# A change to a kernel

A Trainium2 kernel in Tile. Each change is traced through the code before it is run; then its result is given, and at the end why.

## The inputs

From the reference program:

~~~python
D_MODEL = 1024
BATCH = 1
SEQ = 512
DEPTH = 1
DEC_BATCH = 1
DEC_SEQ = 512
PAST_LEN = 128
MIX_WIDTH = D_MODEL
RET_WIDTH = MIX_WIDTH // 2
SSM_WIDTH = MIX_WIDTH - RET_WIDTH
RET_HEADS = 4
RET_HEAD_DIM = RET_WIDTH // RET_HEADS
RET_CHUNK = 128
ROPE_BASE = 10000.0
SSM_GROUP = 16
SSM_GROUPS = SSM_WIDTH // SSM_GROUP
SSM_STATE = 64
DT_MIN = 1e-3
DT_MAX = 1e-1
D_FF = 2816
CONV_WIDTH = 3
EPS = 1e-6
IN_WIDTH = 4 * RET_WIDTH + SSM_WIDTH
kernel_name = "hybrid_retention_s5_encoder"
_drawn_inputs = setup_inputs
def setup_inputs(seed: int = 0) -> dict:
    key = jax.random.key(seed)
    ks = jax.random.split(key, 24)
    f32 = jnp.float32
    nrm = lambda k, s, sc: jax.random.normal(k, s, f32) * sc
    n_idx = jnp.arange(SSM_STATE, dtype=f32)
    sdir = (DEPTH, 2, SSM_GROUPS)
    return {
        "x_prompt": jax.random.normal(ks[0], (BATCH, SEQ, D_MODEL), f32),
        "x_sample": jax.random.normal(ks[1], (DEC_BATCH, DEC_SEQ, D_MODEL), f32),
        "norm_mix": 1.0 + nrm(ks[2], (DEPTH, D_MODEL), 0.02),
        "w_in": nrm(ks[3], (DEPTH, D_MODEL, IN_WIDTH), D_MODEL ** -0.5),
        "ret_gn_gain": 1.0 + nrm(ks[4], (DEPTH, RET_WIDTH), 0.02),
        "s5_lambda_re": -0.5 + nrm(ks[5], sdir + (SSM_STATE,), 0.01),
        "s5_lambda_im": math.pi * n_idx + nrm(ks[6], sdir + (SSM_STATE,), 0.01),
        "s5_log_dt": jax.random.uniform(ks[7], sdir, f32, math.log(DT_MIN), math.log(DT_MAX)),
        "s5_B_re": nrm(ks[8], sdir + (SSM_STATE, SSM_GROUP), (2 * SSM_GROUP) ** -0.5),
        "s5_B_im": nrm(ks[9], sdir + (SSM_STATE, SSM_GROUP), (2 * SSM_GROUP) ** -0.5),
        "s5_C_re": nrm(ks[10], sdir + (SSM_GROUP, SSM_STATE), SSM_STATE ** -0.5),
        "s5_C_im": nrm(ks[11], sdir + (SSM_GROUP, SSM_STATE), SSM_STATE ** -0.5),
        "s5_D": nrm(ks[12], (DEPTH, SSM_WIDTH), 1.0),
        "s5_glu_w": nrm(ks[13], (DEPTH, SSM_WIDTH, SSM_WIDTH), SSM_WIDTH ** -0.5),
        "s5_glu_b": nrm(ks[14], (DEPTH, SSM_WIDTH), 0.01),
        "w_out": nrm(ks[15], (DEPTH, MIX_WIDTH, D_MODEL), MIX_WIDTH ** -0.5),
        "norm_ffn": 1.0 + nrm(ks[16], (DEPTH, D_MODEL), 0.02),
        "w_up": nrm(ks[17], (DEPTH, D_MODEL, 2 * D_FF), D_MODEL ** -0.5),
        "conv_w": nrm(ks[18], (DEPTH, CONV_WIDTH, 2 * D_FF), CONV_WIDTH ** -0.5),
        "conv_b": nrm(ks[19], (DEPTH, 2 * D_FF), 0.01),
        "w_down": nrm(ks[20], (DEPTH, D_FF, D_MODEL), D_FF ** -0.5),
        "norm_final": 1.0 + nrm(ks[21], (D_MODEL,), 0.02),
    }
def setup_inputs(seed=0):
    import zlib
    import numpy as np
    out = dict(_drawn_inputs(seed))
    spreads = {}
    factors = {'norm_mix': 2.988,
     'ret_gn_gain': 6.801,
     's5_lambda_re': 200.0,
     's5_C_im': 110.152,
     's5_glu_b': 189.086,
     'norm_ffn': 10.848,
     'conv_b': 21.665,
     'norm_final': 20.689,
     's5_lambda_im': 39.32,
     's5_log_dt': 40.664,
     's5_B_re': 55.352,
     's5_B_im': 52.728,
     's5_C_re': 64.0}
    for name, (base, spread) in spreads.items():
        noise = np.random.default_rng([zlib.crc32(name.encode()), seed]).standard_normal(out[name].shape)
        drawn = base * np.exp(spread * noise) if base else spread * noise
        out[name] = __import__('jax').numpy.asarray(drawn.astype(out[name].dtype))
    for name, factor in factors.items():
        out[name] = (out[name] * factor).astype(out[name].dtype)
    return out
~~~

## The kernel

This version passes the check below. Parts that the changes do not touch are left out, as marked.

~~~python
import math
from contextlib import ExitStack
import numpy as np
import concourse.bass as bass
import concourse.tile as tile
from concourse import mybir
from concourse._compat import with_exitstack
F32 = mybir.dt.float32
F32R = mybir.dt.float32r
I32 = mybir.dt.int32
AF = mybir.ActivationFunctionType
ALU = mybir.AluOpType
PSUM = bass.MemoryType.PSUM
DRAM = bass.MemoryType.DRAM
P = 128
NK = 8
NT = 1024
NH = 4
NG = 32
NF = 22
EPS = 1e-6
SX = 64
XD = 2 * NG * SX
RSQRT_MAGIC = 1597463007.0
RND = 12582912.0
# ... lines 26 to 31 left out
INV_PI = 0.3183098861837907
def with_free(ap, offset, dims):
    return bass.AP(tensor=ap.tensor, offset=ap.offset + offset, ap=[list(ap.ap[0])] + [list(d) for d in dims])
@with_exitstack
def trunk_kernel(ctx: ExitStack, tc: tile.TileContext, xT, w_in, w_out, w_up, w_dn, w_glu, vec, s5p, s5d, cst, gain, outT):
    nc = tc.nc
    V, A, G, T = nc.vector, nc.scalar, nc.gpsimd, nc.tensor
    cp = ctx.enter_context(tc.tile_pool(name="cp", bufs=1))
    wp = ctx.enter_context(tc.tile_pool(name="wp", bufs=2))
    gp = ctx.enter_context(tc.tile_pool(name="gp", bufs=GSLOTS))
    pp = ctx.enter_context(tc.tile_pool(name="pp", bufs=1, space=PSUM))
    dp = ctx.enter_context(tc.tile_pool(name="dp", bufs=1, space=DRAM))
    ctx.enter_context(tc.manual_schedule(engines={mybir.EngineType.PE}))
    def slot(dt, name):
        return gp.tile([P, NT], dt, tag="g", name=name)
    def bank(tag, name):
        return pp.tile([P, 512], F32, tag="pb", name=name, bufs=8)
    def mm(out, lhsT, rhs, start, stop):
        T.matmul(out, lhsT, rhs, start=start, stop=stop, skip_group_check=True)
    def mm3(out, aH, aL, bH, bL, start, stop):
        mm(out, aH, bH, start, False)
        mm(out, aH, bL, False, False)
        mm(out, aL, bH, False, stop)
    def tt(out, a, b, op, eng=None):
        (eng or V).tensor_tensor(out=out, in0=a, in1=b, op=op)
    def ts(out, a, s1, op0, s2=None, op1=None):
        if s2 is None:
            V.tensor_scalar(out=out, in0=a, scalar1=s1, scalar2=None, op0=op0)
        else:
            V.tensor_scalar(out=out, in0=a, scalar1=s1, scalar2=s2, op0=op0, op1=op1)
    def stt(out, a, s, b, op0, op1):
        V.scalar_tensor_tensor(out=out, in0=a, scalar=s, in1=b, op0=op0, op1=op1)
    def act(out, a, func=AF.Copy, **kw):
        A.activation(out=out, in_=a, func=func, **kw)
    def hs(h, n=P):
        return slice(h * n, (h + 1) * n)
    def wsplit(raw, name, low=None, alloc=None):
        wH = alloc(F32R, f"{name}_H") if alloc else wp.tile([P, NT], F32R, tag="wH", name=f"{name}_H")
        wL = alloc(F32R, f"{name}_L") if alloc else wp.tile([P, NT], F32R, tag="wL", name=f"{name}_L")
        act(wH, raw)
        tt(wL, raw, wH[:, :].bitcast(F32), ALU.subtract, low or G)
        return wH, wL
    def wload(src, name):
        raw = wp.tile([P, NT], F32, tag="raw", name=f"{name}_r")
        nc.sync.dma_start(out=raw, in_=src)
        return raw
    def wchunk(src, name, low=None, alloc=None):
        return wsplit(wload(src, name), name, low, alloc)
    def rsqrt(dst, src, scale, tmp=None, v=None, t=None):
        if tmp is not None:
            v = tmp.tile(list(dst.shape), F32, tag="rs_v", name="rs_v", bufs=2)[:, :]
            t = tmp.tile(list(dst.shape), F32, tag="rs_t", name="rs_t", bufs=2)[:, :]
        ts(v, src, scale, ALU.mult, EPS, ALU.add)
        ts(dst.bitcast(I32), v.bitcast(I32), -0.5, ALU.mult, RSQRT_MAGIC, ALU.add)
        for _ in range(3):
            tt(t, dst, dst, ALU.mult)
            stt(t, t, -0.5, v, ALU.mult, ALU.mult)
            stt(dst, t, 1.5, dst, ALU.add, ALU.mult)
    vecs = cp.tile([P, VEC_COLS], F32, name="vecs")
    ident = cp.tile([P, P], F32, name="ident")
    ones = cp.tile([P, P], F32, name="ones")
    A.dma_start(out=vecs, in_=vec)
    V.memset(ones, 1.0)
    first_act = cp.tile([P, 1], F32, name="first_act")
    act(first_act, ones[:, 0:1])
    gmix, gffn, gfin = vecs[:, 0:8], vecs[:, 8:16], vecs[:, 16:24]
    glub = vecs[:, 24:28]
    cw = vecs[:, 28:28 + 132].rearrange("p (j f) -> p j f", j=3)
    cb = vecs[:, 160:204]
    hglub = cp.tile([P, 4], F32, name="hglub")
    rr = cp.tile([P, 16], F32, name="rr")
    hr = cp.tile([P, 8], F32, name="hr")
    gains = cp.tile([P, 512], F32, name="gains")
    v_sp = dp.tile([4, P, 2, 512], F32, name="v_sp")
    g_sp = dp.tile([4, P, 2, 512], F32, name="g_sp")
    z_sp = dp.tile([16, NG, 240], F32, name="z_sp")
    c_sp = dp.tile([2, 4, P, 8, P], F32, name="c_sp")
    s5 = ExitStack()
    s1 = s5.enter_context(tc.tile_pool(name="s1", bufs=1))
    early = ExitStack()
    pq = early.enter_context(tc.tile_pool(name="pq", bufs=1))
    xH, xL = [], []
    sqs = slot(F32, "sqs")
    xraw = {}
    def load_x(kf):
        raw = pq.tile([P, NT], F32, tag="xraw", name=f"x{kf}_r", bufs=4)
        nc.sync.dma_start(out=raw, in_=xT[kf])
        xraw[kf] = raw
    def split_x(kf):
        raw = xraw[kf]
        h, lo_ = slot(F32R, f"x{kf}_H"), slot(F32R, f"x{kf}_L")
        act(h, raw, scale=gmix[:, kf:kf + 1])
        stt(lo_, raw, gmix[:, kf:kf + 1], h[:, :].bitcast(F32), ALU.mult, ALU.subtract)
        xH.append(h)
        xL.append(lo_)
    def square_x(kf):
        raw = xraw.pop(kf)
        if kf == 0:
            act(sqs, raw, AF.Square)
        else:
            sq = pq.tile([P, NT], F32, tag="sq", name=f"sq{kf}", bufs=2)
            act(sq, raw, AF.Square)
            tt(sqs, sqs, sq, ALU.add, G)
    def x_block(t, kind, b):
        if kind == "u":
            return t[:, :].rearrange("p (s i) -> p s i", i=8)[:, :, b]
        return t[:, hs(b)]
    wi, wg = {}, {}
    def need_w(j, part):
        if j == 10:
            if 0 not in wg:
                wg[0] = wchunk(w_glu[0], "wg0")
        elif (j, part) not in wi:
            wi[j, part] = wchunk(w_in[2 * j + part], f"wi{j}_{part}", V if j == 0 else None)
    def project(j, kind, evac, hook=None):
        banks = [bank("pm", f"pj{j}_{b}") for b in range(4)]
        for kf in range(NK):
            if hook:
                hook(kf)
            if kf == 0:
                need_w(j, 0)
                need_w(j, 1)
            if kf == 4:
                need_w(j + 1, 0)
            wH, wL = wi[j, kf // 4]
            cs = hs(kf % 4, 256)
            for b in range(8):
                out = banks[b // 2][:, hs(b % 2, 256)]
                mm3(out, x_block(xH[kf], kind, b), x_block(xL[kf], kind, b), wH[:, cs], wL[:, cs],
                    kf == 0 and b % 2 == 0, kf == NK - 1)
            yield 2.62
        del wi[j, 0], wi[j, 1]
        if j < 9:
            need_w(j + 1, 1)
        for b in range(8):
            evac(b, banks[b // 2][:, hs(b % 2, 256)])
            if b % 2:
                yield 0.0
    u_all = []
    def evac_u(hh):
        def f(i, ps):
            if i == 0:
                u_all.extend(slot(F32, f"u_all{2 * hh + n}") for n in range(2))
            if i % 2 or hh == 0:
                for n in range(2):
                    act(u_all[2 * hh + n][:, :].rearrange("p (g i c) -> p g i c", g=8, i=8)[:, :, 7 - i, :],
                        ps[:, hs(n)].rearrange("p (g c) -> p g c", g=8), scale=rr[:, i:i + 1])
            else:
                for n in range(2):
                    ts(u_all[2 * hh + n][:, :].rearrange("p (g i c) -> p g i c", g=8, i=8)[:, :, 7 - i, :],
                       ps[:, hs(n)].rearrange("p (g c) -> p g c", g=8), rr[:, i:i + 1], ALU.mult)
        return f
    def spill(dst, t, b, hh):
        for m in range(2):
            nc.sync.dma_start(out=dst[b // 2 - 1 + m, :, :, hs(hh, 256)],
                              in_=t[:, hs(m, 512)].rearrange("p (b f) -> p b f", b=2))
    def evac_v(hh):
        stage = [None]
        def f(b, ps):
            if b % 4 == 0:
                stage[0] = slot(F32, f"vst{hh}{b}")
            act(stage[0][:, hs(b % 4, 256)], ps, scale=rr[:, 8 + b:9 + b])
            if b % 4 == 3:
                spill(v_sp, stage[0], b, hh)
        return f
    def evac_g(hh):
        stage = [None, None]
        def f(b, ps):
            if b % 4 == 0:
                stage[0], stage[1] = slot(F32, f"gst{hh}{b}"), slot(F32, f"gth{hh}{b}")
            t, th_ = stage[0][:, hs(b % 4, 256)], stage[1][:, hs(b % 4, 256)]
            act(th_, ps, AF.Tanh, scale=hr[:, b:b + 1])
            stt(t, ps, hr[:, b:b + 1], gains[:, hs(hh, 256)], ALU.mult, ALU.mult)
            stt(t, th_, 1.0, t, ALU.add, ALU.mult)
            if b % 4 == 3:
                spill(g_sp, stage[0], b, hh)
        return f
    rot = {}
    rpool = []
    def evac_rot(kind, hh):
        def f(b, ps):
            rp, trigr = rpool
            if (kind, b) not in rot:
                rot[kind, b] = rp.tile([P, 512], F32, tag="rot", name=f"rot_{kind}{b}", bufs=17)
            t1 = rp.tile([P, 256], F32, tag="rt1", name=f"rt1_{kind}{b}{hh}", bufs=2)
            t2 = rp.tile([P, 256], F32, tag="rt2", name=f"rt2_{kind}{b}{hh}", bufs=2)
            swp = with_free(ps, 64, [[128, 2], [-64, 2], [1, 64]])
            cc = with_free(trigr[:, b, 0:64], 0, [[0, 4], [1, 64]])
            ss = with_free(trigr[:, b, 64:192], 0, [[0, 2], [64, 2], [1, 64]])
            tt(t1[:, :].rearrange("p (h d) -> p h d", h=4), ps.rearrange("p (h d) -> p h d", h=4), cc, ALU.mult)
            tt(t2[:, :].rearrange("p (h x d) -> p h x d", h=2, x=2), swp, ss, ALU.mult)
            tt(rot[kind, b][:, hs(hh, 256)], t1[:, :], t2[:, :], ALU.add, G)
        return f
    NS = 2 * NG
    NJ = 9
# ... lines 227 to 229 left out
    def s5_params():
        par = pq.tile([P, 3 * NS], F32, name="par")
        A.dma_start(out=par, in_=s5p[:, 0:3 * NS])
        bst = []
        def load_bc():
            for j, n in enumerate(("b_re", "b_im", "c_re", "c_im")):
                bst.append(slot(F32, n))
                nc.sync.dma_start(out=bst[j], in_=s5p[:, 3 * NS + j * NT:3 * NS + (j + 1) * NT])
        def sm(name):
            return pq.tile([P, NS], F32, tag=name, name=name)
        def horner(out, x, coefs):
            ts(out, x, coefs[0], ALU.mult)
            yield
            for c in coefs[1:]:
                stt(out, out, c, x, ALU.add, ALU.mult)
                yield
        def nearest(out, x, m):
            ts(out, x, m, ALU.mult)
            yield
            ts(out, out, RND, ALU.add)
            yield
            ts(out, out, RND, ALU.subtract)
            yield
        def exp_parts(x, hi_, kf, r, e):
            ts(x, x, -87.0, ALU.max, hi_, ALU.min)
            yield
            yield from nearest(kf, x, LOG2E)
            stt(r, kf, -LN2_HI, x, ALU.mult, ALU.add)
            yield
            stt(r, kf, -LN2_LO, r, ALU.mult, ALU.add)
            yield
            yield from horner(e, r, [1.0 / 5040, 1.0 / 720, 1.0 / 120, 1.0 / 24, 1.0 / 6, 0.5, 1.0])
        def pow2(p, k):
            ts(p, k, 127.0, ALU.add, 8388608.0, ALU.mult)
            return p[:, :].bitcast(F32)
        def both(*gens):
            gens = list(gens)
            while gens:
                for g in list(gens):
                    try:
                        next(g)
                    except StopIteration:
                        gens.remove(g)
                    else:
                        yield
        lre, lim, ldt = par[:, 0:NS], par[:, NS:2 * NS], par[:, 2 * NS:3 * NS]
        kf, r, e = sm("kf"), sm("r"), sm("e")
        qi = pq.tile([P, NS], I32, name="qi")
# ... lines 278 to 292 left out
        def magnitude():
            yield from exp_parts(xr, 0.0, kf, r, e)
            q3 = pow2(qi, kf)
            yield
            tt(em1, e, q3, ALU.mult)
            yield
            ts(k2, q3, 1.0, ALU.subtract)
            yield
            tt(mag, em1, q3, ALU.add)
            yield
            tt(em1, em1, k2, ALU.add)
            yield
# ... lines 305 to 325 left out
        def denominator():
            tt(den, lre, lre, ALU.mult)
            yield
            tt(t0, lim, lim, ALU.mult)
            yield
            tt(den, den, t0, ALU.add)
            yield
            V.reciprocal(out=den, in_=den)
            yield
        yield from both(angle(), magnitude(), denominator())
        load_bc()
        PR = pq.tile([P, NJ, NS], F32, name="PR")
        PI = pq.tile([P, NJ, NS], F32, name="PI")
        tq = pq.tile([P, 4, NS], F32, name="tq")
        tq2 = pq.tile([P, 4, NS], F32, name="tq2")
# ... lines 341 to 384 left out
        Vp = s1.tile([P, NS, NJ], F32, name="Vp")
        Wp = s1.tile([P, NS, NJ], F32, name="Wp")
        for d in range(2):
            gs = slice(d * NG, (d + 1) * NG)
            def src(x, rows):
                a = x[rows, :, gs]
                if d == 0:
                    return with_free(a, 0, [[1, NG], [NS, NJ]])
                return with_free(a, (NJ - 1) * NS, [[1, NG], [-NS, NJ]])
# ... lines 394 to 397 left out
        a8r = s1.tile([P, NS, 2], F32, name="a8r")
        a8i = s1.tile([P, NS, 2], F32, name="a8i")
# ... lines 400 to 405 left out
        def as3(t):
            return t[:, :].rearrange("p (g c) -> p g c", c=16)
# ... lines 408 to 417 left out
    def s5_main():
        Vp, Wp, bbr, bbi, c_re, c_im = (s5t[n] for n in ("Vp", "Wp", "bbr", "bbi", "c_re", "c_im"))
        sp = s5.enter_context(tc.tile_pool(name="sp", bufs=1))
        bcat = sp.tile([P, NT + 16], F32, name="bcat")
# ... lines 422 to 424 left out
        Dd = sp.tile([P, 128], F32, name="Dd")
        nc.sync.dma_start(out=Dd, in_=s5d)
        X = sp.tile([P, 2 * XD], F32, name="X")
# ... lines 428 to 430 left out
        def powers(coef_a, coef_b, gd0, j0, nj, name, eng):
            out = sp.tile([P, 4, nj, 16], F32, tag=f"pw{nj}", name=name, bufs=4)
            tmp = sp.tile([P, 4, nj, 16], F32, tag=f"pt{nj}", name=name + "t", bufs=1)
            o, t = out[:, :, :, :], tmp[:, :, :, :]
            ca, cb_ = (with_free(c[:, gd0 * 16:gd0 * 16 + 1], 0, [[16, 4], [0, nj], [1, 16]]) for c in (coef_a, coef_b))
            va, vb = (with_free(v[:, gd0, j0:j0 + 1], 0, [[NJ, 4], [1, nj], [0, 16]]) for v in (Vp, Wp))
            tt(o, ca, va, ALU.mult, eng)
            tt(t, cb_, vb, ALU.mult, eng)
            tt(o, o, t, ALU.add, eng)
            return out
        U = []
        def u_transposes():
            for n in range(8):
                if n % 2 == 0:
                    U.append(slot(F32, f"U{n // 2}"))
                ps = bank("ps", f"pu{n}")
                for j in range(4):
                    T.transpose(ps[:, hs(j)], u_all[n // 2][:, (n % 2) * 512 + j * P:(n % 2) * 512 + (j + 1) * P], ident)
                act(U[n // 2][:, hs(n % 2, 512)], ps)
                yield
        def Ug(g):
            return U[g // 8][:, hs(g % 8)]
        def s_pieces():
            pcs = [(d, n) for n in range(8) for d in range(2)]
            bp, ls = {}, {}
            def tr(k):
                d, n = pcs[k]
                pt = bank("ps", f"pbt{d}{n}")
                for j in range(4):
                    T.transpose(pt[:, hs(j)], bp[k][:, j, :, :].rearrange("p a b -> p (a b)"), ident)
                ls[k] = sp.tile([P, 512], F32, tag="ls", name=f"ls{d}{n}", bufs=2)
                act(ls[k], pt)
            def sm_(k):
                d, n = pcs[k]
                px = bank("ps", f"px{d}{n}")
                for j in range(4):
                    mm(px[:, hs(j)], ls[k][:, hs(j)], Ug(4 * n + j), j == 0, True)
                act(Xv[:, d, 4 * n:4 * n + 4, :, (1 - d):(64 - d)],
                    px[:, :].rearrange("p (g s k) -> p g s k", g=4, s=2)[:, :, :, d:63 + d])
# ... lines 470 to 478 left out
        def scan():
            def xs(rows, f, b):
                a = X[rows, f:f + 1]
                return with_free(a, 0, [[XD + b - f, 2], [SX, NS]])
            full = slice(0, P)
            ar, ai = (x[:, :, :].rearrange("p (d g) s -> p d (g s)", d=2) for x in (s5t["a8r"], s5t["a8i"]))
            for s in range(1, 63):
                t1 = sp.tile([P, 2, NS], F32, tag="t1", name=f"t1_{s}", bufs=2)
                t2 = sp.tile([P, 2, NS], F32, tag="t2", name=f"t2_{s}", bufs=2)
# ... lines 488 to 493 left out
        def taps():
            for b in range(4):
                cpw = {}
                for n in range(2):
# ... lines 498 to 503 left out
                    if n == 0:
                        pz = bank("ps", f"pz{b}")
                    for j in range(4):
                        g = 8 * b + 4 * n + j
                        q_, x_ = (g % 8) // 2, g % 2
                        rows = slice(32 * q_, 32 * q_ + 32)
                        mm(pz[rows, x_ * 240:x_ * 240 + 128], bcat[:, 512 + g * 16:512 + g * 16 + 32],
                           cpw[n, 1][:, j, 1:9, :].rearrange("p a b -> p (a b)"), x_ == 0, False)
                        mm(pz[rows, x_ * 240 + 112:x_ * 240 + 240], bcat[:, g * 16:g * 16 + 32],
                           cpw[n, 0][:, j, 0:8, :].rearrange("p a b -> p (a b)"), False, True)
                Z = sp.tile([P, 480], F32, tag="z", name=f"Z{b}", bufs=1)
                act(Z, pz[:, 0:480])
# ... lines 516 to 521 left out
        def y_load(n):
            toep = slot(F32, f"toep{n}")
            for i in range(8):
                nc.sync.dma_start(out=toep[16 * i:16 * i + 16, :].rearrange("p (g w) -> p g w", g=8),
                                  in_=z_sp[:, 8 * n:8 * n + 8, 16 * i:16 * i + 128])
            cl = []
            for d in range(2):
                t = slot(F32, f"cy{d}{n}")
                nc.sync.dma_start(out=t[:, :].rearrange("p (g w) -> p g w", g=8), in_=c_sp[d, n])
                cl.append(t)
            s5t["y", n] = toep, cl
        def y_out():
            prev = None
            def transposes(n, ysb):
                yt = slot(F32, f"yT{n}")
                for m in range(2):
                    pt = bank("ps", f"pyt{n}{m}")
                    for j in range(4):
                        T.transpose(pt[:, hs(j)], ysb[:, hs(4 * m + j)], ident)
                    V.tensor_copy(out=yt[:, :].rearrange("p (s i) -> p i s", i=8)[:, 4 * m:4 * m + 4, :],
                                  in_=pt[:, :].rearrange("p (i s) -> p i s", i=4))
                yT.append(yt)
            for n in range(4):
                toep, cl = s5t.pop(("y", n))
# ... lines 546 to 548 left out
                for m in range(2):
                    py = bank("ps", f"py{n}{m}")
                    for j in range(4):
                        g = 8 * n + 4 * m + j
                        out = py[:, hs(j)]
                        mm(out, Ug(g), toep[:, hs(4 * m + j)], j == 0, False)
                        for d in range(2):
                            mm(out, Xv[:, d, g, :, :].rearrange("p s k -> p (s k)"), cl[d][:, hs(4 * m + j)], False, d == 1)
                    act(ysb[:, :].rearrange("p (i g c) -> p g i c", g=8, i=8)[:, 4 * m:4 * m + 4],
                        py[:, :].rearrange("p (g i c) -> p g i c", g=4, i=8), AF.Gelu_apprx_tanh)
                    yield
                if prev:
                    transposes(*prev)
                prev = (n, ysb)
            yield
            transposes(*prev)
        return u_transposes, s_pieces, scan, taps, y_load, y_out
    clock = [0.0]
    def main_stream():
        def first(kf):
            if kf + 4 < NK:
                load_x(kf + 4)
            if kf + 1 < NK:
                split_x(kf + 1)
            if kf < NK - 1:
                square_x(kf)
            if kf == NK - 2:
                square_x(NK - 1)
        warm = bank("ps", "warm")
        for _ in range(T_WARM):
            mm(warm[:, 0:P], ones, ones, True, True)
        raw0 = wp.tile([P, NT], F32, tag="raw", name="wi0_0_r")
        nc.sync.dma_start(out=raw0[:, 0:256], in_=w_in[0, :, 0:256])
        load_x(0)
        nc.sync.dma_start(out=raw0[:, 256:NT], in_=w_in[0, :, 256:NT])
        for kf in range(1, 4):
            load_x(kf)
        w0 = [wp.tile([P, NT], F32R, tag="w" + n, name="wi0_0_" + n) for n in "HL"]
        def first_w(c):
            act(w0[0][:, c], raw0[:, c])
            tt(w0[1][:, c], raw0[:, c], w0[0][:, c].bitcast(F32), ALU.subtract)
        first_w(slice(0, 256))
        split_x(0)
        first_w(slice(256, NT))
        wi[0, 0] = w0
        g0_ = project(0, "u", evac_u(0), hook=first)
        for kf in range(NK - 1):
            yield next(g0_)
        pr = bank("ps", "pr")
        for i in range(8):
            mm(pr[:, i:i + 1], x_block(sqs, "u", i), ones[:, 0:1], i == 0, True)
            mm(pr[:, 8 + i:9 + i], x_block(sqs, "c", i), ones[:, 0:1], False, True)
        rsqrt(rr[:, :], pr[:, 0:16], 1.0 / NT, cp)
        ts(hr, rr[:, 8:16], 0.5, ALU.mult)
        yield from g0_
        u_done.append(0)
        yield from project(1, "u", evac_u(1))
        u_done.append(1)
        for hh in range(2):
            yield from project(2 + hh, "c", evac_g(hh))
        for hh in range(2):
            yield from project(4 + hh, "c", evac_v(hh))
        yield from project(6, "c", lambda b, ps: pend.append((b, ps)))
    pend = []
    def s5_stream():
        yield 0.0
        A.dma_start(out=ident, in_=cst[:, 0:P])
        ts(hglub, glub, 0.5, ALU.mult)
        t = 0.0
        for _ in s5_params():
            t += T_PAR
            yield t
        A.dma_start(out=gains, in_=gain)
        early.close()
        u_tr, s_p, scan, taps, y_load, y_out = s5_main()
        gens, sps = u_tr(), s_p()
        streams.append((max(t, clock[0]), taps_stream(taps)))
        k = 0
        for half, t0 in ((0, T_U0), (1, T_U1)):
            t = max(t, t0)
            while half not in u_done:
                yield t
                t = clock[0] + 0.1
            for _ in range(4):
                next(gens)
                clock[0] += 0.44
                t += 0.5
                yield t
            while k < (11 if half == 0 else 19):
                next(sps)
                clock[0] += 1.3
                k += 1
# ... lines 641 to 643 left out
        for _ in scan():
            t += T_SC
            yield t
        while not taps_done:
# ... lines 648 to 651 left out
        for _ in y_out():
            clock[0] += 3.0
            t += T_Y
            yield t
    taps_done, u_done = [], []
    def taps_stream(taps):
        t = clock[0]
        for _ in taps():
            t += T_TC
            yield t
        taps_done.append(1)
    streams = [(0.0, s5_stream())]
    todo = main_stream()
    more = True
    while more or streams:
        if more:
            cost = next(todo, None)
            if cost is None:
                more = False
            else:
                clock[0] += cost
        while True:
            due = [x for x in streams if not more or x[0] <= clock[0]]
            if not due:
                break
            it = min(due, key=lambda x: x[0])
            streams.remove(it)
            nt = next(it[1], None)
            if nt is not None:
                streams.append((nt, it[1]))
    s5.close()
    ret = ExitStack()
    rp = ret.enter_context(tc.tile_pool(name="rp", bufs=1))
    trig = slot(F32, "trig")
    nc.sync.dma_start(out=trig[:, 0:768], in_=cst[:, 128:896])
    trigr = rp.tile([P, 8, 192], F32, name="trigr")
    for b in range(8):
        ts(trigr[:, b, :], trig[:, hs(b % 4, 192)], rr[:, 8 + b:9 + b], ALU.mult)
    dmask = rp.tile([P, 512], F32, name="dmask")
    xi = slot(F32, "xi")
    zt_ = rp.tile([P, 12], F32, name="zt_")
# ... lines 693 to 695 left out
    def hview(t):
        return t.rearrange("p (h n) -> p h n", h=NH)
    def bh(cols):
        return with_free(cols, 0, [[1, NH], [0, P]])
    def rtile(tag, bufs, name, dt=F32):
        return rp.tile([P, 512], dt, tag=tag, name=name, bufs=bufs)
    ev = evac_rot("k", 0)
    for b, ps in pend:
        ev(b, ps)
    vch, Rst = {}, {}
    def load_v(s):
        for c2 in range(2):
            vt = slot(F32, f"vt{s}{c2}")
            nc.sync.dma_start(out=vt, in_=v_sp[2 * s + c2].rearrange("p b f -> p (b f)"))
            vch[s, 2 * c2], vch[s, 2 * c2 + 1] = vt[:, 0:512], vt[:, 512:1024]
    def kv_states(s):
        if True:
            Rs = [slot(F32, f"R{s}{n}") for n in range(3)]
            prev = {}
            for n in range(3):
                for tag, zc, order in (("f", 0, [0, 1, 2, 3]), ("b", 4, [3, 2, 1, 0])):
# ... lines 717 to 719 left out
                    if n:
                        dec = rtile("misc", 2, f"dec{tag}{s}{c}")
                        tt(hview(dec[:, :]), hview(prev[tag]), bh(zt_[:, 8:12]), ALU.mult, G)
                    yield
                    pk = bank("ps", f"pk{tag}{s}{c}")
                    for h in range(NH):
                        mm(pk[:, hs(h)], kz[:, hs(h)], vch[s, c][:, hs(h)], h == 0, True)
# ... lines 727 to 733 left out
        yield
    def run(*gens):
        for g in gens:
            for _ in g:
                pass
    catH, catL = [None] * 8, [None] * 8
    yH, yL = [], []
    def glu_split(n):
        if True:
            h_, l_ = slot(F32R, f"y{n}_H"), slot(F32R, f"y{n}_L")
            act(h_, yT[n])
            tt(l_, yT[n][:, :], h_[:, :].bitcast(F32), ALU.subtract, G if n % 2 else V)
            yH.append(h_)
            yL.append(l_)
# ... lines 748 to 752 left out
        wH, wL = wg[o // 2]
        oo = o % 2
        catH[4 + o], catL[4 + o] = slot(F32R, f"cat{4 + o}_H"), slot(F32R, f"cat{4 + o}_L")
        for hf in range(2):
# ... lines 757 to 766 left out
    wo, pwo = {}, {}
# ... lines 768 to 771 left out
    for kf, _ in enumerate(project(9, "c", evac_rot("q", 1))):
# ... lines 773 to 779 left out
        for j, kind in enumerate("qk"):
# ... lines 781 to 793 left out
    def stage_b(b):
        qk_t, qf, qb = rt[b]
        pst = bank("ps", f"pst{b}")
        for h in range(NH):
            mm(pst[:, hs(h)], qk_t[1][:, hs(h)], qk_t[0][:, hs(h)], h == 0, True)
        st = rtile("st", 2, f"st{b}")
        tt(st[:, :], pst[:, :], dmask[:, :], ALU.mult)
        rt[b] = st, qf, qb
    osb, ssq, rsq, gts = {}, {}, {}, {}
    def stage_c(b):
        s, c = divmod(b, 4)
        st, qf, qb = rt.pop(b)
        if b % 2 == 0:
            ssq[b // 2] = rp.tile([P, 8], F32, tag="ss", name=f"ss{b}", bufs=2)
        osb[b] = rtile("rot", 17, f"osb{b}")
        gts[b] = rtile("rot", 17, f"gt{b}")
        nc.sync.dma_start(out=gts[b], in_=g_sp[b // 2][:, b % 2, :])
        po = bank("ps", f"po{b}")
        for h in range(NH):
            mm(po[:, hs(h)], st[:, hs(h)], vch[s, c][:, hs(h)], h == 0, False)
            if qf is not None:
                mm(po[:, hs(h)], qf[:, hs(h)], Rst[s, "f", c][:, hs(h)], False, qb is None)
            if qb is not None:
                mm(po[:, hs(h)], qb[:, hs(h)], Rst[s, "b", c][:, hs(h)], False, True)
        oc = osb[b]
        V.tensor_copy(out=oc, in_=po)
        junk = rtile("misc", 2, f"junk{b}")
        for h in range(NH):
            act(junk[:, hs(h)], po[:, hs(h)], AF.Square, accum_out=ssq[b // 2][:, 4 * (b % 2) + h:4 * (b % 2) + h + 1])
    def stage_d(s):
        rsq[s] = rp.tile([P, 8], F32, tag="rs", name=f"rs{s}", bufs=2)
        rsqrt(rsq[s][:, :], ssq[s][:, :], 1.0 / P, rp)
    def stage_e(b):
        s, c = divmod(b, 4)
        oc = osb[b]
        gt = gts[b]
        if b % 2:
            for h in range(NH):
                act(oc[:, hs(h)], oc[:, hs(h)], scale=rsq[b // 2][:, 4 * (b % 2) + h:4 * (b % 2) + h + 1])
            tt(oc, oc[:, :], gt[:, :], ALU.mult, G)
            return
        for h in range(NH):
            stt(oc[:, hs(h)], oc[:, hs(h)], rsq[b // 2][:, 4 * (b % 2) + h:4 * (b % 2) + h + 1], gt[:, hs(h)], ALU.mult, ALU.mult)
    def stage_f(b):
        oc = osb[b]
        pt = bank("pm", f"prt{b}")
        for h in range(NH):
            T.transpose(pt[:, hs(h)], oc[:, hs(h)], ident)
        for h in range(NH):
            act(catH[h][:, hs(b)], pt[:, hs(h)])
            tt(catL[h][:, hs(b)], pt[:, hs(h)], catH[h][:, hs(b)].bitcast(F32), ALU.subtract)
# ... lines 845 to 850 left out
    def out_mm(o, kbs):
        wH, wL = wo[o]
        for hf in range(2):
            fs = hs(hf, 512)
            if (o, hf) not in pwo:
                pwo[o, hf] = bank("pm", f"pw{o}{hf}")
            for kb in kbs:
                mm3(pwo[o, hf], wH[:, hs(kb)], wL[:, hs(kb)], catH[kb][:, fs], catL[kb][:, fs], kb == 4, kb == 3)
    for step in range(9):
        if step < 8:
            stage_a(step)
        if 0 <= step - 1 < 8:
            stage_b(step - 1)
        next(kvs, None)
        if step > 1:
            stage_c(step - 2)
            next(kvs, None)
        if step in (3, 5, 7):
            stage_d(step // 2 - 1)
            stage_e(step - 3)
            stage_e(step - 2)
        if step in (5, 6, 7, 8):
            stage_f(step - 5)
    wo[1] = wchunk(w_out[1], "wo1")
    stage_c(7)
    stage_d(3)
# ... lines 877 to 884 left out
    ret.close()
    g2 = ctx.enter_context(tc.tile_pool(name="g2", bufs=G2SLOTS))
    def slot2(dt, name):
        return g2.tile([P, NT], dt, tag="g2", name=name)
    acc, x2H, x2L = [], [], []
    def token_rsqrt(sq, name, hf):
        pr = bank("ps", f"pr{name}{hf}")
        for i in range(4):
            mm(pr[:, i:i + 1], sq[:, hs(4 * hf + i)], ones[:, 0:1], i == 0, True)
        rt_ = cp.tile([P, 4], F32, tag="rt", name=f"rt{name}{hf}", bufs=2)
        rsqrt(rt_[:, :], pr[:, 0:4], 1.0 / NT, cp)
        rb = []
        for i in range(4):
            rb.append(cp.tile([P, P], F32, tag="rb", name=f"rb{name}{hf}{i}", bufs=4))
            ts(rb[i], ones, rt_[:, i:i + 1], ALU.mult)
        yield
        pb = bank("ps", f"pb{name}{hf}")
        for i in range(4):
            mm(pb[:, hs(i)], rb[i], ident, i == 0, True)
        yield pb
    upw = {}
    sq2 = slot(F32, "sq2")
    for o in range(8):
        xr_ = wload(xT[o], f"xr{o}")
        if o == 7:
            upw[0] = wchunk(w_up[0], "wu0")
        if 0 < o < 7:
            wo[o + 1] = wchunk(w_out[o + 1], f"wo{o + 1}")
        out_mm(o, range(4) if o < 2 else [4, 5, 6, 7, 0, 1, 2, 3])
        acc.append(slot(F32, f"acc{o}"))
        alloc = slot2 if o < G2SLOTS // 2 else slot
        h_, l_ = alloc(F32R, f"x2_{o}_H"), alloc(F32R, f"x2_{o}_L")
        x2H.append(h_)
        x2L.append(l_)
        for hf in range(2):
            fs = hs(hf, 512)
            tt(acc[o][:, fs], pwo[o, hf][:, :], xr_[:, fs], ALU.add)
        act(h_, acc[o], scale=gffn[:, o:o + 1])
        stt(l_, acc[o], gffn[:, o:o + 1], h_[:, :].bitcast(F32), ALU.mult, ALU.subtract)
        if o == 0:
            act(sq2, acc[o], AF.Square)
        else:
            sq = slot(F32, f"sqo{o}")
            act(sq, acc[o], AF.Square)
            tt(sq2[:, :], sq2[:, :], sq[:, :], ALU.add, G)
    R2 = slot(F32, "R2")
    ups = [x for f in range(NF) for x in (f, NF + f)]
    def up_mm(n):
        fb = ups[n]
        wH, wL = upw.pop(n)
        if n % 4 in (1, 2):
            down_load(2 * (n // 4) + n % 4 - 1)
        if n + 1 < len(ups):
            upw[n + 1] = wchunk(w_up[ups[n + 1]], f"wu{ups[n + 1]}")
        pz = [bank("pm", f"pz{fb}{hf}") for hf in range(2)]
        for hf in range(2):
            fs = hs(hf, 512)
            for kb in range(8):
                mm3(pz[hf], wH[:, hs(kb)], wL[:, hs(kb)], x2H[kb][:, fs], x2L[kb][:, fs], kb == 0, kb == 7)
        return fb, pz
    def conv(fb, pz):
        z = slot(F32, f"z{fb}")
        c = slot(F32, f"c{fb}")
        for hf in range(2):
            tt(z[:, hs(hf, 512)], pz[hf][:, :], R2[:, hs(hf, 512)], ALU.mult)
        act(c, z, AF.Identity, scale=cw[:, 1, fb:fb + 1], bias=cb[:, fb:fb + 1])
        yield c
        c2, z2 = (t[:, :].rearrange("p (s t) -> p s t", s=2) for t in (c, z))
        stt(c2[:, :, 1:], z2[:, :, :-1], cw[:, 0, fb:fb + 1], c2[:, :, 1:], ALU.mult, ALU.add)
        stt(c2[:, :, :-1], z2[:, :, 1:], cw[:, 2, fb:fb + 1], c2[:, :, :-1], ALU.mult, ALU.add)
        if fb < NF:
            cval[fb] = c
            return
        yield
        act(c, c, AF.Gelu_apprx_tanh)
        yield
        cv = cval.pop(fb - NF)
        tt(cv, cv[:, :], c[:, :], ALU.mult)
        aH, aL = slot(F32R, f"a{fb}_H"), slot(F32R, f"a{fb}_L")
        act(aH, cv)
        yield
        tt(aL, cv[:, :], aH[:, :].bitcast(F32), ALU.subtract)
        acts[fb - NF] = aH, aL
    cval = {}
    acts = {}
    dnw = {}
    def down_load(fb):
        raw = slot(F32, f"wd{fb}_r")
        nc.sync.dma_start(out=raw, in_=w_dn[fb])
        dnw[fb] = wsplit(raw, f"wd{fb}", None, slot)
    def down(j, hf, side=None, after=None):
        fs = hs(hf, 512)
        for o in range(8):
            pd = bank("ps", f"pd{j}{o}{hf}")
            for n in range(2):
                wH, wL = dnw[2 * j + n]
                aH, aL = acts[2 * j + n]
                mm3(pd, wH[:, hs(o)], wL[:, hs(o)], aH[:, fs], aL[:, fs], n == 0, n == 1)
            tt(acc[o][:, fs], pd[:, :], acc[o][:, fs], ALU.add)
            if after:
                after(o)
            if side and o > 0:
                next(side, None)
    R2h = [token_rsqrt(sq2, "2", hf) for hf in range(2)]
    prev = None
    for n in range(2 * NF):
        fb, pz = up_mm(n)
        if n == 0:
            for g_ in R2h:
                next(g_)
        if n == 1:
            for hf in range(2):
                act(R2[:, hs(hf, 512)], next(R2h[hf]))
        if prev:
            run(conv(*prev))
        prev = (fb, pz)
        if n % 4 == 0 and 0 < n < 2 * NF - 4:
            for hf in range(2):
                down(n // 4 - 1, hf)
    cg = conv(*prev)
    for hf in range(2):
        down(9, hf, cg)
    run(cg)
    def final(q):
        qs = hs(q, 256)
        sq3 = slot(F32, f"sq3{q}")
        pr = bank("ps", f"pf{q}")
        for o in range(8):
            if o == 0:
                act(sq3[:, 0:256], acc[o][:, qs], AF.Square)
            elif o < 7:
                sq = sq3[:, 256 + 256 * (o % 2):512 + 256 * (o % 2)]
                act(sq, acc[o][:, qs], AF.Square)
                tt(sq3[:, 0:256], sq3[:, 0:256], sq, ALU.add)
            else:
                act(sq3[:, 768:NT], acc[o][:, qs], AF.Square)
            if o < 7:
                yield
        mm(pr[:, 0:256], ones, sq3[:, 0:256], True, False)
        mm(pr[:, 0:256], ones, sq3[:, 768:NT], False, True)
        R3 = slot(F32, f"R3{q}")
        rsqrt(R3[:, 0:256], pr[:, 0:256], 1.0 / NT, None, R3[:, 256:512], R3[:, 512:768])
        for o in range(8):
            act(acc[o][:, qs], acc[o][:, qs], scale=gfin[:, o:o + 1])
        yield
        yield
        for o in range(8):
            tt(acc[o][:, qs], acc[o][:, qs], R3[:, 0:256], ALU.mult, G if o in (2, 4, 7) else V)
            nc.sync.dma_start(out=outT[o, :, qs], in_=acc[o][:, qs])
            yield
    fin = []
    for q in range(4):
        qs = hs(q, 256)
        cur = final(q)
        for o in range(8):
            pd = bank("ps", f"pe{o}{q}")
            for n in range(2):
                wH, wL = dnw[20 + n]
                aH, aL = acts[20 + n]
                mm3(pd[:, 0:256], wH[:, hs(o)], wL[:, hs(o)], aH[:, qs], aL[:, qs], n == 0, n == 1)
            tt(acc[o][:, qs], pd[:, 0:256], acc[o][:, qs], ALU.add)
            for g_ in fin:
                next(g_, None)
            if o > 0:
                next(cur, None)
        fin.append(cur)
    for g_ in fin:
        run(g_)
T_WARM = 14
T_PAR = 0.33
T_U0 = 36.0
T_U1 = 48.0
T_SP = 2.0
T_SC = 1.3
T_TC = 5.0
T_Y = 3.0
GSLOTS = 26
G2SLOTS = 16
VEC_COLS = 204
def _consts():
    f = np.float32
    n = np.arange(P)
    c = np.zeros((P, 2444), f)
    c[:, 0:128] = np.eye(P, dtype=f)
    inv = (f(10000.0) ** (-np.arange(64, dtype=f) / f(64))).astype(f)
    t = (np.arange(4)[None, :] * P + n[:, None]).astype(f)
    ang = t[:, :, None] * inv[None, None, :]
    sn = np.sin(ang)
    c[:, 128:896] = np.concatenate([np.cos(ang), -sn, sn], -1).reshape(P, 768)
    lg = np.log1p(-2.0 ** (-5.0 - np.arange(NH)))
    sc = 128.0 ** -0.5
    diff = np.abs(n[:, None] - n[None, :])
    c[:, 896:1408] = (np.exp(lg[None, :, None] * diff[:, None, :]) * sc).reshape(P, 512)
    c[:, 1408:1920] = np.exp(lg[:, None] * (n + 1.0)[None, :]).reshape(1, 512)
    c[:, 1920:2432] = np.exp(lg[:, None] * (128.0 - n)[None, :]).reshape(1, 512)
    c[:, 2432:2436] = np.exp(lg[None, :] * (127.0 - n)[:, None]) * sc
    c[:, 2436:2440] = np.exp(lg[None, :] * n[:, None]) * sc
    c[:, 2440:2444] = np.exp(lg * 128.0)[None, :]
    return c
def _arrange(a):
    c = np.ascontiguousarray
    x = np.concatenate([a["x_prompt"], a["x_sample"]], 0)
    x = x.reshape(NT, NK, P).transpose(1, 2, 0)
    w = a["w_in"][0].reshape(2, 4, P, 10, 256)
    w = w.transpose(3, 0, 2, 1, 4)
    order = [8, 9, 6, 7, 4, 5, 2, 3, 0, 1]
    w_in = w[order].reshape(20, P, NT)
    def tiles(m, nb):
        return m.reshape(-1, P, nb, P).transpose(2, 1, 0, 3).reshape(nb, P, -1)
    w_glu = tiles(a["s5_glu_w"][0], 4).reshape(2, 2, P, 512).transpose(0, 2, 1, 3).reshape(2, P, NT)
    def col(v, n):
        return v.reshape(n, P).T
# ... lines 1097 to 1099 left out
    def dup(m):
        return np.concatenate([m, m], 0)
    def lam(m):
        return dup(m[0].transpose(2, 0, 1).reshape(64, 64))
    ldt = np.broadcast_to(a["s5_log_dt"][0].reshape(1, 64), (P, 64))
    bb = [dup(a[n][0].transpose(2, 0, 1, 3).reshape(64, NT)) for n in ("s5_B_re", "s5_B_im")]
    cc = [dup(a[n][0].transpose(3, 0, 1, 2).reshape(64, NT)) for n in ("s5_C_re", "s5_C_im")]
    s5p = np.concatenate([lam(a["s5_lambda_re"]), lam(a["s5_lambda_im"]), ldt] + bb + cc, 1)
    s5d = np.zeros((4, 32, 4, 2, 16), np.float32)
# ... lines 1109 to 1111 left out
    return {
        "xT": c(x), "w_in": c(w_in), "w_out": c(tiles(a["w_out"][0], 8)), "w_up": c(tiles(a["w_up"][0], 44)),
        "w_dn": c(a["w_down"][0].reshape(NF, P, NT)), "w_glu": c(w_glu), "vec": c(vec), "s5p": c(s5p),
        "s5d": c(s5d.reshape(P, 128)), "cst": _consts(),
        "gain": c(np.broadcast_to(a["ret_gn_gain"][0][None, :], (P, 512))),
    }
def kernel(**inputs):
    import concourse.bacc as _bacc
    from concourse.bass_utils import run_bass_kernel_spmd as _run
    arrays = _arrange({k: np.asarray(v) for k, v in inputs.items()})
    nc = _bacc.Bacc("TRN2", target_bir_lowering=False, num_devices=1)
    args = [nc.dram_tensor(f"in_{n}", v.shape, mybir.dt.from_np(v.dtype), kind="ExternalInput").ap()
            for n, v in arrays.items()]
    args.append(nc.dram_tensor("out_T", (NK, P, NT), F32, kind="ExternalOutput").ap())
    with tile.TileContext(nc, schedule_with_timeline_sim=True) as tc:
        trunk_kernel(tc, *args)
    r = _run(nc, [{f"in_{n}": v for n, v in arrays.items()}], core_ids=[0])
    y = r.results[0]["out_T"].reshape(NT, 2, 512).transpose(1, 2, 0)
    return np.ascontiguousarray(y[0:1]), np.ascontiguousarray(y[1:2])
~~~

## The check

Each version is built for the chip and then run in the instruction-level simulator with its race detector on. The run must end, and the outputs must be finite and agree with the reference within bounds. A version can fail by a data race, a semaphore race, a deadlock, NaN or inf, wrong values, a read of memory that it has not written, or a refusal by the build. The simulator fills memory that was never written with NaN and refuses most reads of bytes that still belong to an earlier tile. Tile gives a tile its slot at its first write; tiles of one tag take their slots in the order in which the code first writes them, while other ready work may be reordered; a deadlock over slots is found when the kernel is built.

## Change 1, to the kernel above

~~~diff
--- before.py
+++ after.py
@@ -592,8 +592,11 @@
         first_w(slice(256, NT))
         wi[0, 0] = w0
         g0_ = project(0, "u", evac_u(0), hook=first)
-        for kf in range(NK - 1):
+        for kf in range(NK):
             yield next(g0_)
+        g1_ = project(1, "u", evac_u(1))
+        need_w(1, 1)
+        yield next(g1_)
         pr = bank("ps", "pr")
         for i in range(8):
             mm(pr[:, i:i + 1], x_block(sqs, "u", i), ones[:, 0:1], i == 0, True)
@@ -602,7 +605,7 @@
         ts(hr, rr[:, 8:16], 0.5, ALU.mult)
         yield from g0_
         u_done.append(0)
-        yield from project(1, "u", evac_u(1))
+        yield from g1_
         u_done.append(1)
         for hh in range(2):
             yield from project(2 + hh, "c", evac_g(hh))
@@ -909,7 +912,7 @@
         if o == 7:
             upw[0] = wchunk(w_up[0], "wu0")
         if 0 < o < 7:
-            wo[o + 1] = wchunk(w_out[o + 1], f"wo{o + 1}")
+            wo[o + 1] = wchunk(w_out[o + 1], f"wo{o + 1}", V if o == 1 else None)
         out_mm(o, range(4) if o < 2 else [4, 5, 6, 7, 0, 1, 2, 3])
         acc.append(slot(F32, f"acc{o}"))
         alloc = slot2 if o < G2SLOTS // 2 else slot
@@ -1001,52 +1004,69 @@
         if n % 4 == 0 and 0 < n < 2 * NF - 4:
             for hf in range(2):
                 down(n // 4 - 1, hf)
-    cg = conv(*prev)
-    for hf in range(2):
-        down(9, hf, cg)
-    run(cg)
+    run(conv(*prev))
+    def last_mm(pd, o, cs, fbs, start, stop):
+        for fb in fbs:
+            wH, wL = dnw[fb]
+            aH, aL = acts[fb]
+            mm3(pd, wH[:, hs(o)], wL[:, hs(o)], aH[:, cs], aL[:, cs], start and fb == fbs[0], stop and fb == fbs[-1])
     def final(q):
         qs = hs(q, 256)
         sq3 = slot(F32, f"sq3{q}")
-        pr = bank("ps", f"pf{q}")
         for o in range(8):
-            if o == 0:
-                act(sq3[:, 0:256], acc[o][:, qs], AF.Square)
-            elif o < 7:
-                sq = sq3[:, 256 + 256 * (o % 2):512 + 256 * (o % 2)]
-                act(sq, acc[o][:, qs], AF.Square)
-                tt(sq3[:, 0:256], sq3[:, 0:256], sq, ALU.add)
-            else:
-                act(sq3[:, 768:NT], acc[o][:, qs], AF.Square)
-            if o < 7:
-                yield
-        mm(pr[:, 0:256], ones, sq3[:, 0:256], True, False)
-        mm(pr[:, 0:256], ones, sq3[:, 768:NT], False, True)
-        R3 = slot(F32, f"R3{q}")
-        rsqrt(R3[:, 0:256], pr[:, 0:256], 1.0 / NT, None, R3[:, 256:512], R3[:, 512:768])
+            sq = sq3[:, 0:256] if o == 0 else sq3[:, 768:NT] if o == 7 else sq3[:, hs(1 + o % 2, 256)]
+            act(sq, acc[o][:, qs], AF.Square)
+            if 0 < o < 7:
+                tt(sq3[:, 0:256], sq3[:, 0:256], sq, ALU.add, G)
+            yield
+        yield
+        pr = bank("ps", f"pr3{q}")
+        for i in range(2):
+            mm(pr[:, i:i + 1], sq3[:, hs(i)], ones[:, 0:1], i == 0, False)
+        for i in range(2):
+            mm(pr[:, i:i + 1], sq3[:, hs(6 + i)], ones[:, 0:1], False, True)
+        rt_ = cp.tile([P, 2], F32, tag="rt3", name=f"rt3{q}", bufs=2)
+        rsqrt(rt_[:, :], pr[:, 0:2], 1.0 / NT, cp)
+        rb = []
+        for i in range(2):
+            rb.append(cp.tile([P, P], F32, tag="rb", name=f"rb3{q}{i}", bufs=4))
+            ts(rb[i], ones, rt_[:, i:i + 1], ALU.mult)
         for o in range(8):
             act(acc[o][:, qs], acc[o][:, qs], scale=gfin[:, o:o + 1])
-        yield
-        yield
+            if o % 4 == 3:
+                yield
+        pb = bank("ps", f"pb3{q}")
+        for i in range(2):
+            mm(pb[:, hs(i)], rb[i], ident, i == 0, True)
+        R3 = sq3[:, 256:512]
+        act(R3, pb[:, 0:256])
         for o in range(8):
-            tt(acc[o][:, qs], acc[o][:, qs], R3[:, 0:256], ALU.mult, G if o in (2, 4, 7) else V)
+            if o in (2, 4, 7):
+                tt(acc[o][:, qs], acc[o][:, qs], R3, ALU.mult, G)
+            else:
+                tt(acc[o][:, qs], pb[:, 0:256], acc[o][:, qs], ALU.mult)
             nc.sync.dma_start(out=outT[o, :, qs], in_=acc[o][:, qs])
-            yield
-    fin = []
-    for q in range(4):
-        qs = hs(q, 256)
+            if o % 4 == 3:
+                yield
+    h0 = hs(0, 512)
+    pds = [bank("ps", f"pe{o}") for o in range(8)]
+    for o in range(8):
+        last_mm(pds[o], o, h0, (18, 19), True, False)
+    fin = [final(0), final(1)]
+    for o in range(8):
+        last_mm(pds[o], o, h0, (20, 21), False, True)
+        tt(acc[o][:, h0], pds[o][:, :], acc[o][:, h0], ALU.add)
+        for g_ in fin:
+            next(g_, None)
+    for q in (2, 3):
         cur = final(q)
         for o in range(8):
             pd = bank("ps", f"pe{o}{q}")
-            for n in range(2):
-                wH, wL = dnw[20 + n]
-                aH, aL = acts[20 + n]
-                mm3(pd[:, 0:256], wH[:, hs(o)], wL[:, hs(o)], aH[:, qs], aL[:, qs], n == 0, n == 1)
-            tt(acc[o][:, qs], pd[:, 0:256], acc[o][:, qs], ALU.add)
+            last_mm(pd[:, 0:256], o, hs(q, 256), (18, 19, 20, 21), True, True)
+            tt(acc[o][:, hs(q, 256)], pd[:, 0:256], acc[o][:, hs(q, 256)], ALU.add)
+            next(cur)
             for g_ in fin:
                 next(g_, None)
-            if o > 0:
-                next(cur, None)
         fin.append(cur)
     for g_ in fin:
         run(g_)
@@ -1055,9 +1075,9 @@
 T_U0 = 36.0
 T_U1 = 48.0
 T_SP = 2.0
-T_SC = 1.3
+T_SC = 1.37
 T_TC = 5.0
-T_Y = 3.0
+T_Y = 3.6
 GSLOTS = 26
 G2SLOTS = 16
 VEC_COLS = 204
~~~

### Trace

1. The diff, in order.
   - `main_stream`: `range(NK - 1)` becomes `range(NK)`. `g1_ = project(1, ...)` is created, then `need_w(1, 1)` and one `next(g1_)` run before `pr`. Touches `wi`, wp tags raw/wH/wL, and PSUM tag "pb".
   - `yield from g1_` replaces the fresh `project(1, ...)`.
   - `wo2` is split with its low part on Vector.
   - `down(9, ...)` goes. `last_mm` sums fbs 18 to 21.
   - `final(q)` is rewritten: column sums in `pr3`, `rt_`, `rb`, broadcast `pb3`, `R3` inside `sq3`.
   - New driver: eight banks `pe0..7` for the first half, then q = 2, 3.
   - `T_SC` and `T_Y` change.

2. Weights in the first hunk: is `wi[1, 0]` present when `next(g1_)` runs?
   - `project(0)` at kf = 4 calls `need_w(1, 0)`, and all eight kf trips are now done, so it is.
   - `need_w(1, 1)` takes the slots of `wi[0, 1]`, whose last reader, the kf = 7 matmuls, is already written in the code. With `bufs=2`, the live pair is (1,0),(1,1).
   - The later `need_w(j + 1, 1)` inside g0_ finds the key and does nothing. `need_w(1, 0)` at kf = 0 of project 1 also finds its key.
   - `xH[0]`, `xL[0]` exist.
   - Weight handling is sound.

3. PSUM slots in the first hunk. Every bank comes from `pp.tile([P, 512], F32, tag="pb", name=name, bufs=8)`; the tag argument "pm" or "ps" is ignored. One tile is 512 × 4 = 2048 bytes, a whole bank, so there are eight slots. In code order of first write:
   - `warm`: 1 tile. Its only accesses are the `T_WARM` matmuls, so it frees early.
   - `pj0_0..pj0_3`: at kf = 0, b = 0..7 writes `banks[b // 2]`, so all four are written on the first trip. They accumulate through kf = 7.
   - `pj1_0..pj1_3`: `next(g1_)` runs kf = 0 with b = 0..7, so again all four are written.
   - `pr`: first written by `mm(pr[:, i:i + 1], x_block(sqs, "u", i), ...)`, after `next(g1_)`.

   With `warm` freed, pj0 and pj1 hold 4 + 4 = 8 slots. `pr` is a ninth live tile.

4. Can any of those eight be released before `pr` is written?
   - pj1 banks: seven more kf trips write them, and `evac_u(1)` reads them. All of this comes after `pr` in the code. TensorE is under `tc.manual_schedule`, so its later matmuls cannot overtake `pr`.
   - pj0 banks: their matmuls are finished, and each is released after its readers in `evac_u(0)`. Block 0 reads `act(u_all[...], ps[:, hs(n)]..., scale=rr[:, i:i + 1])`. With `hh == 0`, every block takes this `act` branch, so every pj0 reader needs `rr`.
   - `rr` is written by `rsqrt(rr[:, :], pr[:, 0:16], ...)`, whose first line is `ts(v, src, scale, ...)` reading `pr`.

   The chain is: `pr` needs a slot; the slot needs `evac_u(0)`; that needs `rr`; that needs `pr`. The cycle closes.

5. Could another stream or earlier value break the cycle?
   - `rr` has no other writer in the printed lines; `hr` only derives from it.
   - `s5_stream` uses banks only after `s5_main()`, through `u_tr` and `s_p`, and those wait on `u_done`, appended after g0_. They free nothing earlier. Some `s5_stream` and `s5_params` lines are left out, but extra banks there could only raise the demand.
   - Reordering other ready work does not help, because first writes of tag "pb" follow code order and pj1 precedes `pr`.
   - Before the change, `pr` came after seven trips of project 0 with only pj0 live: 4 + 1 = 5 slots, and project 1's banks came after `rr` existed. The new early trip alone creates the excess.

6. `wo2` low part on Vector: `tt(wL, raw, wH.bitcast(F32), ALU.subtract, V)` reads two SBUF tiles starting at partition 0 and writes SBUF. That is legal, with the same bytes and values.

7. `final(q)` operands.
   - `sq3`: o = 0 writes 0:256, o = 1..6 alternate 512:768 and 256:512, and o = 7 writes 768:1024. The reads `hs(0)`, `hs(1)` cover 0:256 and `hs(6)`, `hs(7)` cover 768:1024, all written.
   - `pr3`: column 0 starts with the clearing flag; column 1 has no flag, but its bits were just cleared over the bank, so it overwrites; the second pair adds. The Trainium skill's PSUM page describes this idiom: only the first matmul in the bank clears, and the columns are disjoint.
   - `tt(acc, pb, acc, mult)` has one PSUM input on Vector. The GpSimd branch takes `R3`, which lies in SBUF. `R3` is written after the last square read of 256:512.
   - These close correctly.

8. The ending's banks and slots.
   - `pe0..pe7` fill all eight. In the second loop each is read by its add after fbs 20, 21; none of those adds needs a ninth bank. Each `final(0/1)` gets eight `next` calls, reaching only the o = 7 yield, so `pr3` is not requested there.
   - Tag "g": acc 8, `dnw[18..21]` 8, `acts[18..21]` 8, and sq30, sq31 make 26 of `GSLOTS = 26`. `sq32` is a 27th, first written at q = 2, o = 0. It can wait for `sq30`: the PE's `pr30` and `pb30` come before any matmul on `sq32`, and Scalar and Vector work may be reordered past the waiting square. This is tight, but the printed lines show no cycle.
   - `dnw[18]`, `acts[18]` stay in their dictionaries, and `run(conv(*prev))` makes `acts[21]` before the reads.

9. `T_SC` and `T_Y` shift only where stream pieces interleave. Parts of the consuming code are left out, and they are reached only after the region of step 4.

10. Weighing. Step 4 holds on every schedule: nine simultaneously live bank tiles against eight slots, with the only releasable four waiting on data from the ninth. The tight "g" slots in step 8 are only a possible problem and lie much later. The forecast is a slot deadlock around `pr`, found while the kernel is built.

Verdict before the run: it deadlocks (chance of passing: 3 in 100).

### Result

The version deadlocked.

~~~text
DeadlockException: Deadlock detected!
Tile pr_546 (needed by I-547, InstMatmult from kernel.py::50) is waiting for a slot of tag 'pb' of pool 'pp' (bufs=8); all of that tag's slots are held by pj0_0_129, pj0_1_130, pj0_2_131, pj0_3_132, pj1_0_492, pj1_1_493, pj1_2_494, pj1_3_495.
Tile wi3_0_r_1397 (needed by I-1398, InstDMACopy from kernel.py::76) is waiting for a slot of tag 'raw' of pool 'wp' (bufs=2); all of that tag's slots are held by wi2_0_r_741, wi2_1_r_1034.
Tile wi2_0_H_743 (needed by I-745, InstActivation from kernel.py::65) is waiting for a slot of tag 'wH' of pool 'wp' (bufs=2); all of that tag's slots are held by wi1_0_H_337, wi1_1_H_488.
If the tiles on a line above must be live at the same time, raise bufs= for their tag or give some of them another tag.
  line 1146, in kernel: with tile.TileContext(nc, schedule_with_timeline_sim=True) as tc:
~~~

## Trying a fix

Steps 3 and 4 found this fault: `pr_546` is the ninth live tile of tag 'pb' (bufs=8), behind `pj0_0_129` to `pj0_3_132` and `pj1_0_492` to `pj1_3_495`. `pr` can be written before project 1's first trip; that keeps both extra trips.

~~~diff
--- before.py
+++ after.py
@@ -597,5 +597,4 @@
         g1_ = project(1, "u", evac_u(1))
         need_w(1, 1)
-        yield next(g1_)
         pr = bank("ps", "pr")
         for i in range(8):
@@ -604,4 +603,5 @@
         rsqrt(rr[:, :], pr[:, 0:16], 1.0 / NT, cp)
         ts(hr, rr[:, 8:16], 0.5, ALU.mult)
+        yield next(g1_)
         yield from g0_
         u_done.append(0)
~~~

`pr` now needs only a fifth slot. The `pj1` banks still raise the count to nine, but `pj1_3` can take the slot of `pr`, which is free once the first `ts` of `rsqrt` has read it, without any project 1 result. The remaining risk is the ending, which the first fault hid: tag "g" reaches 26 and `sq32` waits for `sq30`. No matmul on the path that frees `sq30` needs `sq32`, so a pass is likely. Chance of passing: 85 in 100.

The patched version passed the check.

The run confirms that the build finds slots for `pr` and every later tile, and that the results agree; the patched version was not run on a chip. The patch cures the fault for the check. It gives up only project 1's early trip as TensorE work ahead of `pr`; that trip is still written before `evac_u(0)`. No run tested the ending's hunk alone.

## Why change 1 failed

The deciding rule comes from the check's text: a tile takes its slot at its first write, and tiles of one tag are first written in code order. A request must therefore never wait for a slot whose release depends on the tile that asks. Before the change, `pr` was written while only project 0's four banks were held, and project 1's banks came after `rr` existed, so every evacuation had its scale before the eight slots could fill.

On a chip. The build stops while the instructions are being ordered, so no program exists and nothing reaches a chip.

The trace in hindsight. The forecast was right, and steps 3 and 4 decided it. One statement in step 5 is false: banks are also used by `taps()` and `y_out()`, and `taps_stream` is added to `streams` before the `u_done` waits, so not every bank user there waits on `u_done`. It changes nothing, because those banks could only raise the demand. Step 8's open doubt, 26 "g" slots with `sq32` as the 27th, is settled for this check: the patched version keeps that ending unchanged and passes, so the slot wait resolves.

To carry over. When a later accumulation is started before an earlier one is evacuated, count the live tiles of the tag by first write at each new request, and check whether the evacuation that would free a slot depends on the tile that is asking for one or on a tile of that tag first written after it.
